# A change to a kernel

A Trainium2 kernel in raw Bass. Each change is traced through the code before it is run; then its result is given, and at the end why.

## The inputs

From the reference program:

~~~python
D_MODEL = 2048
BATCH = 1
SEQ = 256
DEPTH = 1
CHUNK = 64
D_MIX = D_MODEL
D_A = D_MIX // 2
D_B = D_MIX - D_A
GROUP_DIM = 64
N_GROUPS_A = D_A // GROUP_DIM
N_GROUPS_B = D_B // GROUP_DIM
CONV_A_WIDTH = 3
CONV_B_WIDTH = 31
D_IN = 3 * D_A + 2 * D_B
D_FF = 4 * D_MODEL
EPS = 1e-6
HEAD_DIM = 128
H_A = 4
H_B = 6
H_C = 6
N_HEADS = H_A + H_B + H_C
H_SOFT = H_B + H_C
MIX_WIDTH = N_HEADS * HEAD_DIM
N_BRANCH = 3
D_FF_2 = -(-(8 * D_MODEL) // (3 * 256)) * 256
Q_BLOCK = 128
MOBA_BLOCK = 256
MOBA_TOPK = 3
MOBA_Q_CHUNK = 32
DILATIONS = ((128, 1), (512, 4), (2048, 16))
BAND_BLOCK = 128
N_BUCKETS = 32
MAX_DISTANCE = 2048
RMS_EPS = 1e-6
NEG_INF = -1e30
_drawn_inputs = setup_inputs
def setup_inputs(seed=0):
    out = dict(first_inputs(seed))
    for name, value in second_inputs(seed + 1).items():
        if name != "x":
            out[name + "_2"] = value
    return out
def setup_inputs(seed=0):
    import zlib
    import numpy as np
    out = dict(_drawn_inputs(seed))
    spreads = {}
    factors = {'ln_b_gain': 5.358,
     'ln_b_bias': 6.458,
     'mix_post_gain': 3.519,
     'mlp_pre_gain': 4.043,
     'mlp_post_gain': 4.452,
     'g_mix_2': 8.0,
     'q_gain_2': 8.0,
     'k_gain_2': 8.0,
     'g_ffn_2': 6.31}
    for name, (base, spread) in spreads.items():
        noise = np.random.default_rng([zlib.crc32(name.encode()), seed]).standard_normal(out[name].shape)
        drawn = base * np.exp(spread * noise) if base else spread * noise
        out[name] = __import__('jax').numpy.asarray(drawn.astype(out[name].dtype))
    for name, factor in factors.items():
        out[name] = (out[name] * factor).astype(out[name].dtype)
    return out
~~~

## The kernel

This version passes the check below. Parts that the changes do not touch are left out, as marked.

~~~python
from contextlib import ExitStack
import concourse.bass as bass
import numpy as np
from concourse import mybir
F32 = mybir.dt.float32
F32R = mybir.dt.float32r
U16 = mybir.dt.uint16
ACT = mybir.ActivationFunctionType
ALU = mybir.AluOpType
AX = mybir.AxisListType
P = 128
D = 2048
S = 256
TT = S // P
W = 512
NCH = D // W
RING = 4
KS = 2
KT = D // P
SPU = KT // KS
EPS = 1e-6
D_A = D // 2
K_A, K_B = 3, 31
CT = D_A // P
DIRECT = tuple(k for k in range(K_B) if k % 3 == 0)
SCALED = tuple((half, k) for half in range(2) for k in range(K_B) if k % 3)
PAIRS = len(SCALED) // 2
HALF_PAIRS = PAIRS // 2
SUM_RING, ADD_RING = 4, 3
FF1 = 4 * D
FF2 = 5632
NH = 16
H_STICK, H_BLOCK, H_DIL = 4, 6, 6
H_SOFT = H_BLOCK + H_DIL
QSCALE = float(P) ** -0.5
LINE = 384
G_MIXPRE, G_MLPPRE, G_MIX2, G_FFN2 = 0, 16, 32, 48
G_CBIAS, G_LNG, G_LNB, G_CONVA = 64, 72, 80, 88
G_CONVB = 112
G_QG, G_KG = 360, 372
# ... lines 41 to 44 left out
G_END = G_DN3 + 24
T_IN, T_N1, T_N2, T_ATT, T_FF = 0, 12, 20, 28, 32
S_X, S_YA, S_YB, S_N1, S_MLP, S_N2, S_O, S_M, S_N3, S_FF = 0, 8, 12, 16, 24, 56, 64, 80, 88, 96
K_QK, K_ATT = 8, 24
X_MLP, X_QK, X_M, X_N3, X_FF = 0, 16, 24, 28, 32
IN_COLS = [3 * D_A, 4 * D_A, 3 * D_A + W, 4 * D_A + W, D_A, 2 * D_A, D_A + W, 2 * D_A + W, 0, W]
SSUM = (0, 2, 5, 7, 10, 12, 14)
ATT_SLOTS = (7, 11, 15, 18, 22, 25, 27, 30, 32, 35, 37, 39, 42, 44, 47, 49, 52, 54)
BR_SLOTS = (H_STICK // KS, H_BLOCK // KS, H_DIL // KS)
def build_program(nc, t):
    ctx = ExitStack()
    with ctx:
        base = -(-nc.sbuf_base // 32) * 32
        ctx.enter_context(nc.sbuf_tensor("arena", [P, 207 * 256], F32))
        def at(name, kb, shape, dt=F32):
            return nc.alloc_sbuf_tensor_at(name, shape, dt, offset=base + int(kb * 1024))
        def ps(name, shape):
            return ctx.enter_context(nc.psum_tensor(name, shape, F32))
        def sem(name):
            return ctx.enter_context(nc.semaphore(name))
# ... lines 65 to 67 left out
        a_hi = at("a_hi", 48, [P, KT, S], F32R)
        a_lo = at("a_lo", 64, [P, KT, S], F32R)
# ... lines 70 to 126 left out
        qexp = at("qexp", 205.625, [P, 8, 8])
        qss = at("qss", 205.875, [P, 8])
        qms = at("qms", 205.90625, [P, 8])
        qrs = at("qrs", 205.9375, [P, 8])
        mx = at("mx", 206, [P, 2])
        den = at("den", 206.03125, [P, 2])
        rden = at("rden", 206.0625, [P, 2])
        nmx = at("nmx", 206.09375, [P, 2])
        acc = ps("acc", [P, 2, TT, W])
        tp = ps("tp", [P, 2, W])
        sc = ps("sc", [P, W])
        po = ps("po", [P, W])
        turn_banks = ((tp[:, 0, :], tp[:, 1, :]), (sc[:, :], po[:, :]))
        landed = [sem(f"landed{i}") for i in range(RING)]
        hi_ready = sem("hi_ready")
        lo_ready = sem("lo_ready")
        slot_used = sem("slot_used")
        evacuated = sem("evacuated")
        turned = sem("turned")
        split_hi = sem("split_hi")
        split_lo = sem("split_lo")
        took = sem("took")
        z_ready = sem("z_ready")
        planes_ready = sem("planes_ready")
        planes_turned = sem("planes_turned")
# ... lines 152 to 161 left out
        line_out = sem("line_out")
        consts_in = sem("consts_in")
        bias_in = [sem("bias_in0"), sem("bias_in1")]
        out_stored = sem("out_stored")
        const_set = sem("const_set")
        mean_set = sem("mean_set")
        line_mm = sem("line_mm")
        line_ok = sem("line_ok")
        squared = sem("squared")
        squared_v = sem("squared_v")
        tile_taken = sem("tile_taken")
        h_half = sem("h_half")
        ssum = sem("ssum")
        rs_ok = sem("rs_ok")
        h_ready = sem("h_ready")
        step0 = sem("step0")
        conv = [sem("conv0"), sem("conv1")]
        pair_sum = [sem(f"pair_sum{i}") for i in range(SUM_RING)]
        pair_added = sem("pair_added")
        conv_scaled = sem("conv_scaled")
        conv3 = sem("conv3")
        ya = sem("ya")
        ln_pe = sem("ln_pe")
        ln_fold = sem("ln_fold")
        ln_dve = sem("ln_dve")
# ... lines 187 to 236 left out
        def att_points(u, i):
            slot = (u - U_V) * SPU + i
            return [ATT_SLOTS.index(slot)] if slot in ATT_SLOTS else []
        def tap_weight(c, k):
            return cols[:, G_CONVB + CT * k + c:G_CONVB + CT * k + c + 1]
        def tap_first(engine, c):
            return engine.tensor_scalar(convb[:, c, :], gT[:, c, 0:S], tap_weight(c, 0),
                                        cols[:, G_CBIAS + c:G_CBIAS + c + 1], ALU.mult, ALU.add)
        block = ctx.enter_context(nc.Block())
        @block.sync
        def _(sp):
            def load(s, g, src):
                ring = s % RING
                if g is not None:
                    sp.wait_ge(lo_ready, g - RING + 1)
                sp.dma_start(raw[:, ring, 0:src.shape[1]], src).then_inc(landed[ring], 16)
            def ks(s):
                return slice(KS * s, KS * s + KS)
            def turn_planes(n, stage):
                for tk in range(TT):
                    sp.wait_ge(planes_ready, 2 * n + tk + 1)
                    sp.dma_start(
                        planesT[stage].rearrange("p t k s -> p (t k) s")[:, :, tk * P:(tk + 1) * P],
                        planes[stage][:, tk].rearrange("p t c -> p (t c)"), transpose=True
                    ).then_inc(planes_turned, 16)
            def turn_head(i):
                for n in range(H_STICK, NH):
                    if ATT_SLOTS[n] + 2 * RING + 1 == i:
                        sp.wait_ge(p_parted, n - H_STICK + 1)
                        sp.wait_ge(took, K_ATT + n - H_STICK)
                        sp.dma_start(p_planesT.rearrange("p t (k s) -> p (t k) s", s=P),
                                     p_planes.rearrange("p t c -> p (t c)"), transpose=True
                                     ).then_inc(p_turned, 16)
            def load_xt(s):
                sp.dma_start(xt[:, ks(s), :], t["xT"][:, ks(s), :]).then_inc(xt_in[s], 16)
# ... lines 272 to 360 left out
                for s in range(6):
                    g = G_DN3 + 6 * j + s
                    load(g, g, w_dn2[:, 2 * KT + KS * s:2 * KT + KS * s + KS, j * W:(j + 1) * W])
            for j in range(NCH - 1):
                sp.wait_ge(h_ready, 3 * NCH + j + 1)
                sp.dma_start(out_v[:, :, j], h[:, :, j]).then_inc(out_stored, 16)
            for tk in range(TT):
                sp.wait_ge(h_ready, 4 * NCH + tk)
                sp.dma_start(out_v[:, tk, NCH - 1], h[:, tk, NCH - 1]).then_inc(out_stored, 16)
            sp.wait_ge(out_stored, 16 * (NCH + 1))
        @block.tensor
        def _(pe):
            def slots(g0, u, s_from, s_to, hi, lo, split0=None, n=SPU, k0=0, ring0=0, pair=0):
                if s_from == 0 and not (isinstance(u, int) and u < 2):
                    pe.wait_ge(evacuated, u - 1)
                for s in range(s_from, s_to):
                    if split0 is not None:
                        pe.wait_ge(split_lo, split0 + s + 1)
                    pe.wait_ge(lo_ready, g0 + (s + 1))
                    ring = (ring0 + s) % RING
                    for k in range(KS):
                        kt = k0 + KS * s + k
                        for tk in range(TT):
                            out = acc[:, pair, tk, :]
                            xh, xl = (part[:, kt, tk * P:(tk + 1) * P] for part in (hi, lo))
                            wh, wl = w_hi[:, ring, k, :], w_lo[:, ring, k, :]
                            nc.tensor.matmul(out, xh, wl, start=s == 0 and k == 0, stop=False)
                            nc.tensor.matmul(out, xh, wh, start=False, stop=False)
                            mm = nc.tensor.matmul(out, xl, wh, start=False,
                                                  stop=s == n - 1 and k == KS - 1)
                    mm.then_inc(slot_used, 1)
            def by_tile(g0, s_from, n, ring0, pair):
                for tk in range(TT):
                    for s in range(s_from, n):
                        pe.wait_ge(lo_ready, g0 + (s + 1))
                        for k in range(KS):
                            xh, xl = (part[:, KS * s + k, tk * P:(tk + 1) * P]
# ... lines 398 to 402 left out
                                                  stop=s == n - 1 and k == KS - 1)
                    mm.then_inc(slot_used, 1)
            def turn(src, need, free=None, banks=turn_banks[0], need1=None):
                pe.wait_ge(*need)
                for g in range(2):
                    if g and need1 is not None:
                        pe.wait_ge(*need1)
                    if free is not None:
                        pe.wait_ge(free[0], free[1] + g)
                    for k in range(2):
                        for tk in range(TT):
                            c = (2 * g + k) * P
                            tr = nc.tensor.transpose(
                                banks[g][:, (2 * k + tk) * P:(2 * k + tk + 1) * P],
                                src[:, tk, c:c + P], ident[:, :])
                    tr.then_inc(turned, 1)
            def spin_up():
                pe.wait_ge(mean_set, 1)
                for _ in range(22):
                    nc.tensor.matmul(acc[:, 1, 0, 0:P], mean_w[:, :], mean_w[:, :], start=True,
                                     stop=True)
            def keep_up(u, n):
                pe.wait_ge(evacuated, u - 1)
                for _ in range(n):
                    nc.tensor.matmul(acc[:, 0, 0, :], b_hi[:, 0, 0:P],
                                     b_hi[:, 0:2, :].rearrange("p k s -> p (k s)"), start=True,
                                     stop=True)
            def turn_residual(g, u, n, split0):
                keep_up(u, 16 if n == 0 else 19)
                def chunk(c):
                    free = (split_lo, split0 + 2 * c - 3) if c > 1 else None
                    done = (h_ready, n * NCH + c + 1)
                    if c == 0:
                        turn(h[:, :, 0, :], (h_half, n + 1), None, turn_banks[0], done)
                    else:
                        turn(h[:, :, c, :], done, free, turn_banks[c % 2])
                chunk(0)
                slots(g, u, 0, 1, a_hi, a_lo, split0=split0)
                chunk(1)
                slots(g, u, 1, 2, a_hi, a_lo, split0=split0)
                chunk(2)
                slots(g, u, 2, 4, a_hi, a_lo, split0=split0)
                chunk(3)
                slots(g, u, 4, SPU - 2, a_hi, a_lo, split0=split0)
            spin_up()
            slots(G_IN, 0, 0, SPU, a_hi, a_lo, split0=S_X)
            slots(G_IN + SPU, 1, 0, SPU, a_hi, a_lo, pair=1)
            pe.wait_ge(line_in, 48)
            nc.tensor.matmul(po[0:H_SOFT, 0:LINE], relb[:, :], onehot[:, :], start=True,
                             stop=True).then_inc(line_mm, 1)
            pe.wait_ge(ident_in, 16)
            def in_product(u):
                if u in (2, 4, 6, 8):
                    i = u // 2
                    turn(zz, (z_ready, i), (took, 2 * i - 3) if i > 1 else None)
                elif u in (9, 10):
                    turn(ev[:, u % 2 ^ 1], (evacuated, u), (took, 7) if u == 9 else (ya, 1))
            for u in range(2, 9):
                slots(G_IN + u * SPU, u, 0, 3, a_hi, a_lo, pair=u % 2)
                in_product(u)
                slots(G_IN + u * SPU, u, 3, SPU, a_hi, a_lo, pair=u % 2)
            def last_in(s_from, s_to):
                slots(G_IN + 9 * SPU, 9, s_from, s_to, a_hi, a_lo, pair=1)
            last_in(0, 2)
            in_product(9)
            last_in(2, 7)
            pe.wait_ge(ln_fold, 3)
            nc.tensor.matmul(sc[:, 0:S], mean_w[:, :], fold[:, 0, :], start=True, stop=True
                             ).then_inc(ln_pe, 1)
            last_in(7, SPU)
            def out_slots(j, s_from, s_to, split0=None):
                g = G_OUT + (j // 2) * (2 * SPU) + (j % 2) * RING + (RING if s_from >= RING else 0)
                slots(g, U_OUT + j, s_from, s_to, b_hi, b_lo, split0=split0, pair=j % 2)
            out_slots(0, 0, 1, S_YA)
            in_product(10)
            pe.wait_ge(ln_fold, 6)
            for tk in range(TT):
                mm = nc.tensor.matmul(po[:, tk:tk + 1], fold[:, 0, tk * P:(tk + 1) * P],
# ... lines 481 to 483 left out
            out_slots(0, 2, 3, S_YA)
            pe.wait_ge(ln_dve, 5)
            nc.tensor.matmul(sc[:, S:2 * S], ones[:, :], dg.rearrange("p t q -> p (t q)"),
                             start=True, stop=True).then_inc(ln_pe, 1)
# ... lines 488 to 512 left out
            turn_residual(G_QK, U_QK, 1, S_N2)
            pe.wait_ge(split_lo, S_N2 + SPU)
            for i in range(NCH):
                for p_ in range(2):
# ... lines 517 to 519 left out
            def q_of(n):
                return qkT[:, n, :]
            def k_of(n):
                return qkT[:, NH + n, :]
# ... lines 524 to 561 left out
            for u in range(U_V, U_B0):
                g = G_V + (u - U_V) * SPU
                for s in range(SPU - 2 if u == U_V else 0, SPU):
                    slots(g, u, s, s + 1, a_hi, a_lo, pair=u % 2)
                    for n in att_points(u, s):
                        attend(n)
            def branches(g, u, ring0, pair0):
                s0 = 0
                for b, n in enumerate(BR_SLOTS):
                    slots(g + s0, u + b, 0, n, b_hi, b_lo, n=n, k0=KS * s0, ring0=ring0 + s0,
                          pair=(pair0 + b) % 2)
                    s0 += n
            pe.wait_ge(split_lo, S_O + NH)
            branches(G_B0, U_B0, 0, U_B0 % 2)
            for j in range(1, NCH):
# ... lines 577 to 604 left out
        def _(act):
            def ticks(g0, s_from, s_to, ring0=0):
                for s in range(s_from, s_to):
                    ring = (ring0 + s) % RING
                    if isinstance(g0, int):
                        act.wait_ge(landed[ring], 16 * ((g0 + s) // RING + 1))
                        if g0 + s >= RING:
                            act.wait_ge(slot_used, g0 + s - RING + 1)
                    else:
                        act.wait_ge(landed[ring], g0 * 4 + 16 * (s // RING + 1))
                        act.wait_ge(slot_used, g0 + (s - RING + 1))
                    nc.scalar.activation(w_hi[:, ring], raw[:, ring], ACT.Copy).then_inc(hi_ready, 1)
            def evacuate(pair, used, dst, n=None, func=ACT.Copy):
                act.wait_ge(slot_used, used)
                if n is None:
                    nc.scalar.activation(dst, acc[:, pair], func).then_inc(evacuated, 1)
                    return
                for tk in range(TT):
                    a_ = nc.scalar.activation(dst[:, tk], acc[:, pair, tk], func,
                                              scale=rs[:, n, tk:tk + 1])
                a_.then_inc(evacuated, 1)
            def split(turned0, dst, k0, gain0=None, banks=turn_banks[0]):
                for g in range(2):
                    act.wait_ge(turned, turned0 + (g + 1))
                    if gain0 is None:
                        nc.scalar.activation(dst[:, bass.ds(k0 + 2 * g, 2), :].rearrange(
                            "p k s -> p (k s)"), banks[g], ACT.Copy).then_inc(split_hi, 1)
                        continue
                    for k in range(2):
                        kt = k0 + 2 * g + k
                        a_ = nc.scalar.activation(dst[:, kt, :], banks[g][:, k * S:(k + 1) * S],
                                                  ACT.Copy,
                                                  scale=cols[:, gain0 + kt:gain0 + kt + 1])
                    a_.then_inc(split_hi, 1)
            def join_planes(n, stage, free):
                act.wait_ge(planes_turned, 32 * (n + 1))
                act.wait_ge(*free)
                for q in range(2):
                    nc.scalar.activation(
                        joined[stage][:, 2 * q:2 * q + 2, :].rearrange("p k s -> p (k s)").bitcast(
                            U16).rearrange("p (s t) -> p t s", t=2),
                        planesT[stage][:, :, 2 * q:2 * q + 2, :].rearrange("p t k s -> p t (k s)"),
                        ACT.Copy).then_inc(join_done, 1)
            def round_joined(n, stage, dst, k0, gain0=None):
                for q in range(2):
                    act.wait_ge(join_done, 2 * n + q + 1)
                    if gain0 is None:
                        nc.scalar.activation(dst[:, bass.ds(k0 + 2 * q, 2), :],
                                             joined[stage][:, 2 * q:2 * q + 2, :], ACT.Copy
                                             ).then_inc(split_hi, 1)
                        continue
                    for k in (2 * q, 2 * q + 1):
                        a_ = nc.scalar.activation(dst[:, k0 + k, :], joined[stage][:, k, :],
                                                  ACT.Copy,
                                                  scale=cols[:, gain0 + k0 + k:gain0 + k0 + k + 1])
                    a_.then_inc(split_hi, 1)
            def first_tile_squared(n, src, before):
                act.wait_ge(squared, before - 1)
                nc.scalar.activation(junk[:, 1], src, ACT.Square,
                                     accum_out=ssq[:, n, 0, NCH - 1:NCH]).then_inc(squared, 1)
            def squares(n, c, src, before):
                for tk in range(TT):
                    if not (isinstance(before, int) and before + tk < 2):
                        act.wait_ge(squared, before + (tk - 1))
                    nc.scalar.activation(junk[:, tk], src[:, tk], ACT.Square,
                                         accum_out=ssq[:, n, tk, c:c + 1]).then_inc(squared, 1)
# ... lines 671 to 674 left out
            def xt_hi(s):
                act.wait_ge(xt_in[s], 16)
                for kt in (KS * s, KS * s + 1):
                    a_ = nc.scalar.activation(a_hi[:, kt, :], xt[:, kt, :], ACT.Copy,
                                              scale=cols[:, G_MIXPRE + kt:G_MIXPRE + kt + 1])
                a_.then_inc(split_hi, 1)
            for s in range(SPU):
                if s < RING:
# ... lines 683 to 708 left out
            def evacuate_in(u):
                if u == 0:
                    act.wait_ge(rs_ok, 1)
                if u in (2, 4, 6, 8):
                    act.wait_ge(z_ready, u // 2)
                gates = u in (1, 3)
                evacuate(u % 2, G_IN + (u + 1) * SPU, ev[:, u % 2], 0, ACT.Sigmoid if gates else ACT.Copy)
            def take_product(i):
                dst, pad, c0 = (gT, K_B - 1, 4 * i) if i < 2 else (cvT, K_A - 1, 4 * (i - 2))
                if i in (0, 2):
                    act.wait_ge(const_set, 1)
                for g in range(2):
                    act.wait_ge(turned, T_IN + 2 * i + g + 1)
                    nc.scalar.activation(dst[:, c0 + 2 * g:c0 + 2 * g + 2, pad:pad + S],
                                         tp[:, g, :].rearrange("p (c s) -> p c s", c=2),
                                         ACT.Copy).then_inc(took, 1)
            for u in range(10):
                if u == 0:
# ... lines 727 to 757 left out
                if u >= 8:
                    for g in range(2):
                        act.wait_ge(ya, 2 * (u - 8) + g + 1)
                        k0 = 4 * (u - 8) + 2 * g
                        nc.scalar.activation(b_hi[:, k0:k0 + 2, :], yt[:, g], ACT.Copy
                                             ).then_inc(split_hi, 1)
            ticks(G_OUT, RING + 1, RING + 2)
            for c in range(CT):
# ... lines 766 to 770 left out
                if c % 2:
                    act.wait_ge(ln_act, 2 + c + 1)
                    nc.scalar.activation(b_hi[:, CT + c - 1:CT + c + 1, :], yb[:, c - 1:c + 1, :],
                                         ACT.Copy).then_inc(split_hi, 1)
                if c % 4 == 3:
                    ticks(G_OUT, RING + 2 + c // 4, RING + 3 + c // 4)
# ... lines 777 to 785 left out
                    continue
                if j < 2:
                    act.wait_ge(ya, 4)
                else:
                    act.wait_ge(ev_read, j - 1)
                evacuate(j % 2, g + (3 + j % 2) * RING, ev[:, j % 2])
                act.wait_ge(evacuated, U_OUT + j + 1)
                squares(1, j, ev[:, j % 2], 8 + 2 * j)
            def residual(n, g, turned0, gain0, before):
                ticks(g, 3, 4)
                for c, (a_, b_) in enumerate(((4, 4), (4, 5), (5, 6), (6, 8))):
                    ticks(g, a_, b_)
                    split(turned0 + 2 * c, a_hi, 4 * c, gain0, turn_banks[c % 2])
                for c in range(NCH):
                    squares(n, c, h[:, :, c], before + 2 * c)
            residual(2, G_MLP, T_N1, G_MLPPRE, 15)
            def mlp_block(b, last=False):
                g = G_MLP + b * (2 * NCH * SPU)
                def unit_ticks(v, s_from, s_to):
                    if 1 <= v <= NCH:
                        ticks(g, RING + v * SPU, RING + v * SPU + 3)
                        n = X_MLP + b * NCH + (v - 1)
                        join_planes(n, "ff", (split_lo, S_MLP + b * (2 * NCH) + 2 * (v - 1)))
                        round_joined(n, "ff", b_hi, 4 * (v - 1))
                        s_from = 3
                    ticks(g, RING + v * SPU + s_from, RING + v * SPU + s_to)
# ... lines 812 to 835 left out
            def turn_heads(v):
                join_planes(X_QK + v, "qk", (took, K_QK + 2 * v))
                for q in range(2):
                    act.wait_ge(join_done, 2 * (X_QK + v) + q + 1)
                    for k in range(2):
                        head = 4 * v + 2 * q + k
                        a_ = nc.scalar.activation(qkT[:, head, :], joined["qk"][:, 2 * q + k, :],
                                                  ACT.Copy, scale=qkg[:, head:head + 1])
                    a_.then_inc(took, 1)
# ... lines 845 to 854 left out
            def attend(n):
# ... lines 856 to 858 left out
                if n >= 2:
                    act.wait_ge(valued, n - 1)
                    nc.scalar.activation(b_hi[:, n - 2, :], po[:, 0:S], ACT.Copy).then_inc(split_hi, 1)
                if n < H_STICK:
                    act.wait_ge(scored, n + 1)
# ... lines 864 to 897 left out
            def merge(g, mstep0, z0, pair0):
                s0 = 0
                for b, n in enumerate(BR_SLOTS):
                    ticks(g, RING + s0, RING + s0 + n)
                    s0 += n
                    act.wait_ge(z_ready, z0)
                    if b == 2:
                        act.wait_ge(mstep, mstep0 + 1)
                    p_ = (pair0 + b) % 2
                    evacuate(p_, g + s0, ev[:, p_])
# ... lines 908 to 922 left out
            def turn_mid(c):
                join_planes(X_N3 + c, "mix", (split_lo, S_M + 8 + 2 * c))
                round_joined(X_N3 + c, "mix", a_hi, 4 * c, G_FFN2)
                squares(5, c, h[:, :, c], 38 + 2 * c)
# ... lines 927 to 941 left out
                def join(n):
                    join_planes(X_FF + b * NCH + n, "ff",
                                (split_lo, S_FF + b * (2 * NCH) + 2 * n))
                    round_joined(X_FF + b * NCH + n, "ff", b_hi, 4 * n)
# ... lines 946 to 980 left out
                ff_block(G_FF + b * (3 * NCH * SPU), b, NCH, SPU, False)
            ff_block(G_FF3, 2, 3, 6, True)
        @block.vector
        def _(dve):
            def tick(g0, s, ring0=0):
                ring = (ring0 + s) % RING
                dve.wait_ge(hi_ready, g0 + (s + 1))
                nc.vector.tensor_tensor(w_lo[:, ring], raw[:, ring], w_hi[:, ring].bitcast(F32),
                                        ALU.subtract).then_inc(lo_ready, 1)
            def ticks(g0, s_from, s_to):
                for s in range(s_from, s_to):
                    tick(g0, s)
            def split(split0, hi, lo, k0, gain0=None, banks=turn_banks[0]):
                for g in range(2):
                    dve.wait_ge(split_hi, split0 + (g + 1))
                    if gain0 is None:
                        hi_, lo_ = (x[:, bass.ds(k0 + 2 * g, 2), :].rearrange("p k s -> p (k s)")
                                    for x in (hi, lo))
                        nc.vector.tensor_tensor(lo_, banks[g], hi_.bitcast(F32), ALU.subtract
                                                ).then_inc(split_lo, 1)
                        continue
                    for k in range(2):
                        kt = k0 + 2 * g + k
                        v = nc.vector.scalar_tensor_tensor(
                            lo[:, kt, :], banks[g][:, k * S:(k + 1) * S],
                            cols[:, gain0 + kt:gain0 + kt + 1], hi[:, kt, :].bitcast(F32),
                            ALU.mult, ALU.subtract)
                    v.then_inc(split_lo, 1)
            def part_planes(stage, src, ready):
                dve.wait_ge(*ready)
                for tk in range(TT):
                    nc.vector.tensor_copy(planes[stage][:, tk], src[:, tk].bitcast(U16).rearrange(
                        "p (c t) -> p t c", t=2)).then_inc(planes_ready, 1)
            def split_joined(split0, stage, hi, lo, k0, gain0=None):
                for q in range(2):
                    dve.wait_ge(split_hi, split0 + (q + 1))
                    if gain0 is None:
                        nc.vector.tensor_tensor(lo[:, bass.ds(k0 + 2 * q, 2), :],
                                                joined[stage][:, 2 * q:2 * q + 2, :],
                                                hi[:, bass.ds(k0 + 2 * q, 2), :].bitcast(F32),
                                                ALU.subtract).then_inc(split_lo, 1)
                        continue
                    for k in (2 * q, 2 * q + 1):
                        v = nc.vector.scalar_tensor_tensor(
                            lo[:, k0 + k, :], joined[stage][:, k, :],
                            cols[:, gain0 + k0 + k:gain0 + k0 + k + 1],
                            hi[:, k0 + k, :].bitcast(F32), ALU.mult, ALU.subtract)
                    v.then_inc(split_lo, 1)
            def mean_square(n, count):
                dve.wait_ge(squared, count)
                nc.vector.reduce_sum(ms[:, n, :], ssq[:, n], AX.X).then_inc(ssum, 1)
                dve.wait_ge(ssum, SSUM[n] + 1)
                nc.vector.tensor_scalar(ms[:, n, :], ms[:, n, :], 1.0 / D, EPS, ALU.mult, ALU.add
                                        ).then_inc(ssum, 1)
            def three_chunks(n, count):
                dve.wait_ge(squared, count)
                nc.vector.reduce_sum(ms[:, n, :], ssq[:, n, :, 0:NCH - 1], AX.X).then_inc(ssum, 1)
                dve.wait_ge(ssum, SSUM[n] + 1)
                nc.vector.tensor_scalar(ms[:, n, :], ms[:, n, :], 1.0 / D, EPS, ALU.mult, ALU.add
                                        ).then_inc(ssum, 1)
            def fourth_chunk(n, src, spare, count, count_v):
                nc.vector.scalar_tensor_tensor(spare, src, 1.0, src, ALU.mult, ALU.mult,
                                               accum_out=ssq[:, n, 1, NCH - 1:NCH]
                                               ).then_inc(squared_v, 1)
                dve.wait_ge(squared_v, count_v)
                dve.wait_ge(squared, count)
                dve.wait_ge(ssum, SSUM[n] + 2)
                nc.vector.scalar_tensor_tensor(ms[:, n, :], ssq[:, n, :, NCH - 1], 1.0 / D,
                                               ms[:, n, :], ALU.mult, ALU.add).then_inc(ssum, 1)
            nc.vector.memset(qkg[:, :], 1.0).then_inc(step0, 1)
            dve.wait_ge(pre_in, 16)
            def xt_lo(s):
                dve.wait_ge(split_hi, S_X + s + 1)
                for kt in (KS * s, KS * s + 1):
                    v = nc.vector.scalar_tensor_tensor(
                        a_lo[:, kt, :], xt[:, kt, :], cols[:, G_MIXPRE + kt:G_MIXPRE + kt + 1],
                        a_hi[:, kt, :].bitcast(F32), ALU.mult, ALU.subtract)
                v.then_inc(split_lo, 1)
            for s in range(SPU):
                if s < RING:
# ... lines 1061 to 1099 left out
            def add_pair(p_):
                half_ = p_ // HALF_PAIRS
                dve.wait_ge(conv[half_], direct_done[half_])
                if p_:
                    dve.wait_ge(pair_added, p_)
                dve.wait_ge(pair_sum[p_ % SUM_RING], 16 * (p_ // SUM_RING + 1))
                part = convb[:, 4 * half_:4 * half_ + 4, :]
                nc.vector.tensor_tensor(part, part, tap_sum[p_ % SUM_RING][:, :, :], ALU.add
                                        ).then_inc(pair_added, 1)
                pairs_done[0] = p_ + 1
            direct_done, pairs_done = [0, 0], [0]
            direct, short = taps_direct(), [taps_short(0), taps_short(1)]
            def conv_step(n):
                add = n >= 8 and (n - 8) % 8 in (0, 3, 6) and pairs_done[0] < PAIRS
                if add:
                    add_pair(pairs_done[0])
                for _ in range(1 if add else 3):
                    if sum(direct_done) < 8 * len(DIRECT):
                        next(direct, None)
                    else:
                        next(short[n >= 6 * SPU + 2], None)
            def over_channels(half_, row, op):
                part = convb[:, 4 * half_:4 * half_ + 4, :]
                return nc.vector.tensor_tensor(part, part, row.unsqueeze(1).to_broadcast([P, 4, S]), op)
            def fold_channels(src, done):
                nc.vector.tensor_tensor(fold[:, :, :], src[:, 0:4, :], src[:, 4:8, :], ALU.add
                                        ).then_inc(ln_fold, 1)
                dve.wait_ge(ln_fold, done + 1)
                nc.vector.tensor_tensor(fold[:, 0:2, :], fold[:, 0:2, :], fold[:, 2:4, :], ALU.add
                                        ).then_inc(ln_fold, 1)
                dve.wait_ge(ln_fold, done + 2)
                nc.vector.tensor_tensor(fold[:, 0, :], fold[:, 0, :], fold[:, 1, :], ALU.add
                                        ).then_inc(ln_fold, 1)
            def in_gated(u):
                dve.wait_ge(evacuated, u + 1)
                if u > 1:
                    dve.wait_ge(turned, T_IN + u - 1)
                nc.vector.tensor_tensor(zz[:, :, :], ev[:, 0], ev[:, 1], ALU.mult
                                        ).then_inc(z_ready, 1)
            for u in range(10):
# ... lines 1140 to 1173 left out
                if u >= 8:
                    for g in range(2):
# ... lines 1176 to 1179 left out
                        if u == 9:
                            dve.wait_ge(split_lo, S_YA + g + 1)
                        nc.vector.tensor_tensor(
                            yt[:, g], tp[:, g, :].rearrange("p (c s) -> p c s", c=2),
# ... lines 1184 to 1188 left out
                    for g in range(2):
                        c0 = 4 * (u - 8) + 2 * g
                        dve.wait_ge(split_hi, S_YA + 2 * (u - 8) + g + 1)
                        nc.vector.tensor_tensor(b_lo[:, c0:c0 + 2, :], yt[:, g],
                                                b_hi[:, c0:c0 + 2, :].bitcast(F32), ALU.subtract
                                                ).then_inc(split_lo, 1)
                    if u == 9:
                        dve.wait_ge(ln_pool, 1)
# ... lines 1197 to 1201 left out
            for half_ in range(2):
                over_channels(half_, sc[:, S:2 * S], ALU.mult).then_inc(ln_dve, 1)
            tick(G_OUT, RING + 1)
            for c in range(0, CT, 2):
                dve.wait_ge(split_hi, S_YB + c // 2 + 1)
                nc.vector.tensor_tensor(b_lo[:, CT + c:CT + c + 2, :], yb[:, c:c + 2, :],
                                        b_hi[:, CT + c:CT + c + 2, :].bitcast(F32), ALU.subtract
                                        ).then_inc(split_lo, 1)
                if c % 4 == 2:
                    tick(G_OUT, RING + 2 + c // 4)
# ... lines 1212 to 1227 left out
            def gained(c):
                row = gain[:, c * W:(c + 1) * W].unsqueeze(1).to_broadcast([P, TT, W])
                nc.vector.tensor_tensor(wide[:, :, c], wide[:, :, c], row, ALU.mult
                                        ).then_inc(qstep, 1)
            def residual(n, i, g, split0, gain0, fourth):
                def add(c, q=None):
                    a_, b_ = (0, W) if q is None else (q * S, q * S + S)
                    for tk in range(TT):
                        v = nc.vector.scalar_tensor_tensor(
                            h[:, tk, c, a_:b_], wide[:, tk, c, a_:b_], rs[:, n, tk:tk + 1],
                            h[:, tk, c, a_:b_], ALU.mult, ALU.add)
                    v.then_inc(*((h_half, 1) if q == 0 else (h_ready, 1)))
                def remainder(c):
                    split(split0 + 2 * c, a_hi, a_lo, 4 * c, gain0, turn_banks[c % 2])
                dve.wait_ge(rs_ok, n + 1)
                add(0, 0)
                add(0, 1)
                remainder(0)
                add(1)
                ticks(g, 3, 4)
                add(2)
                remainder(1)
                ticks(g, 4, 5)
                fourth()
                add(3)
                remainder(2)
                ticks(g, 5, 7)
                remainder(3)
                ticks(g, 7, 8)
# ... lines 1257 to 1261 left out
            def out_gained():
                row = gain[:, (NCH - 1) * W:D].unsqueeze(1).to_broadcast([P, TT, W])
                nc.vector.tensor_tensor(wide[:, :, NCH - 1], acc[:, 1], row, ALU.mult
                                        ).then_inc(evacuated, 1)
                dve.wait_ge(evacuated, U_MLP)
            residual(1, 0, G_MLP, S_N1, G_MLPPRE, out_gained)
            mean_square(2, 23)
            def mlp_block(b, last=False):
                g, u = G_MLP + b * (2 * NCH * SPU), U_MLP + b * (2 * NCH)
                def unit_ticks(v, s_from, s_to):
                    if 1 <= v <= NCH:
                        ticks(g, RING + v * SPU, RING + v * SPU + 3)
                        split_joined(S_MLP + b * (2 * NCH) + 2 * (v - 1), "ff", b_hi, b_lo,
                                     4 * (v - 1))
                        s_from = 3
                    ticks(g, RING + v * SPU + s_from, RING + v * SPU + s_to)
# ... lines 1278 to 1316 left out
            def down_gained():
                gained(NCH - 1)
                dve.wait_ge(qstep, NCH)
# ... lines 1320 to 1345 left out
                def step(v):
                    v.then_inc(att_dve, 1)
                def behind(stage, m):
                    dve.wait_ge(att_dve, att_dve_at[stage, m])
# ... lines 1350 to 1461 left out
                def lo_of(n):
                    split_joined(S_FF + b * (2 * NCH) + 2 * n, "ff", b_hi, b_lo, 4 * n)
# ... lines 1464 to 1516 left out
        def _(pool):
            nc.gpsimd.memset(mean_w[:, :], 1.0 / D_A).then_inc(mean_set, 1)
            nc.gpsimd.memset(ones[:, :], 1.0)
            nc.gpsimd.memset(half[:, :], -0.5)
            nc.gpsimd.memset(qexp[:, :, :], -0.5)
            nc.gpsimd.memset(gT[:, :, 0:K_B - 1], 0.0)
            nc.gpsimd.memset(cvT[:, :, 0:K_A - 1], 0.0).then_inc(const_set, 1)
            pool.wait_ge(const_set, 1)
            nc.gpsimd.memset(qexp[:, 0:8:4, :], 0.0).then_inc(const_set, 1)
            def root(n):
                pool.wait_ge(ssum, SSUM[n + 1])
                nc.gpsimd.tensor_tensor(rs[:, n, :], ms[:, n, :], half[:, :], ALU.pow
                                        ).then_inc(rs_ok, 1)
            root(0)
            pool.wait_ge(line_ok, 1)
            pool.dma_start(line_dram, line[:, :]).then_inc(line_out, 16)
            pool.dma_start(gain[:, :], bass.AP(t["mix_post_gain"].tensor, 0, [[0, P], [1, D]])
                           ).then_inc(gain1_in, 16)
            for p_ in range(PAIRS):
                pool.wait_ge(conv_scaled, 2 * p_ + 2)
                pool.dma_start(tap_sum[p_ % SUM_RING][:, :, :], tap_add[p_ % ADD_RING][:, :, :],
                               accum_op=ALU.add).then_inc(pair_sum[p_ % SUM_RING], 16)
            pool.wait_ge(ln_dve, 3)
            nc.gpsimd.tensor_tensor(lnr[:, :], lnv[:, :], half[:, :], ALU.pow).then_inc(ln_pool, 1)
            root(1)
            pool.wait_ge(h_ready, NCH)
            nc.gpsimd.memset(wide[:, :, :, :], 0.0).then_inc(wide_zero, 1)
            pool.dma_start(gain[:, :], bass.AP(t["mlp_post_gain"].tensor, 0, [[0, P], [1, D]])
                           ).then_inc(gain2_in, 16)
            root(2)
            for m in range(H_SOFT):
                pool.wait_ge(evacuated, U_MLP + m + 2)
                pool.wait_ge(line_out, 16 * (m + 1))
                pool.dma_start(t["skew_dram"][m], line_dram[m].unsqueeze(0).to_broadcast([P, LINE])
                               ).then_inc(line_out, 16)
            root(3)
            root(4)
            with pool.Fori(0, NCH) as i:
                for p_ in range(2):
                    pool.wait_ge(qstep, i * 6 + (NCH + 3 * p_ + 3))
                    nc.gpsimd.tensor_tensor(
                        qrs[:, :], qms[:, :],
                        qexp[:, bass.ds(i * 2 + p_, 1), :].rearrange("p u g -> p (u g)"),
                        ALU.pow).then_inc(qpool, 1)
            pool.wait_ge(planes_ready, 2 * X_M)
            pool.dma_start(cnt[:, :], t["cnt"]).then_inc(consts_in, 16)
            pool.dma_start(past[:, :], t["past"]).then_inc(consts_in, 16)
            pool.dma_start(tri[:, :], t["tri"]).then_inc(consts_in, 16)
            pool.wait_ge(line_out, 16 * (H_SOFT + 1))
            for m in range(H_SOFT):
                if m >= 2:
                    pool.wait_ge(att_dve, att_dve_at["logits", H_STICK + m - 2])
                src = bass.AP(t["skew_dram"].tensor, m * P * LINE + P - 1, [[LINE - 1, P], [1, S]])
                pool.dma_start(bias[:, m % 2, :], src).then_inc(bias_in[m % 2], 16)
            root(5)
            pool.wait_ge(split_lo, S_N3 + 8)
            nc.gpsimd.memset(wide[:, :, :, :], 0.0).then_inc(wide_zero, 1)
# ... lines 1574 to 1579 left out
    def patterns(x):
        return ((x >= 0) * 1 * (x <= 128) + ((x >= 0) & (x % 4 == 0)) + ((x >= 0) & (x % 16 == 0)))
# ... lines 1582 to 1589 left out
NAMES = ["x", "w_in", "w_out", "mix_post_gain", "w_up", "w_down", "mlp_post_gain", "w_in_2",
         "w_branch_2", "w_out_2", "w_gu_2", "w_down_2", "rel_bias_2"]
COLUMNS = ["mix_pre_gain", "mlp_pre_gain", "g_mix_2", "g_ffn_2", "conv_b_bias", "ln_b_gain",
           "ln_b_bias", "conv_a_w", "conv_b_w", "q_gain_2", "k_gain_2"]
def laid_out(inputs):
    rows = [np.asarray(inputs[n])[0].reshape(-1, P) for n in COLUMNS]
    x = np.asarray(inputs["x"])[0]
    return {"cols": np.concatenate(rows).T,
            "xT": x.T.reshape(KT, P, S).transpose(1, 0, 2)}
def kernel(**inputs):
# ... lines 1600 to 1603 left out
    for name, value in [*[(n, inputs[n]) for n in NAMES], *laid_out(inputs).items(),
# ... lines 1605 to 1607 left out
        args[name] = nc.dram_tensor(name + "_dram", a.shape, mybir.dt.from_np(a.dtype),
                                    kind="ExternalInput").ap()
    args["out"] = nc.dram_tensor("out_dram", (1, S, D), F32, kind="ExternalOutput").ap()
    args["line_dram"] = nc.dram_tensor("line_dram", (H_SOFT, LINE), F32, kind="Internal").ap()
    args["skew_dram"] = nc.dram_tensor("skew_dram", (H_SOFT, P, LINE), F32, kind="Internal").ap()
# ... lines 1613 to 1616 left out
~~~

## The check

Each version is built for the chip and then run in the instruction-level simulator with its race detector on. The run must end, and the outputs must be finite and agree with the reference within bounds. A version can fail by a data race, a semaphore race, a deadlock, NaN or inf, wrong values, a read of memory that it has not written, or a refusal by the build. The simulator fills memory that was never written with NaN and refuses most reads of bytes that still belong to an earlier tile.

## Change 1, to the kernel above

~~~diff
--- before.py
+++ after.py
@@ -171,6 +171,8 @@
         squared_v = sem("squared_v")
         tile_taken = sem("tile_taken")
         h_half = sem("h_half")
+        row_hi = sem("row_hi")
+        row_lo = sem("row_lo")
         ssum = sem("ssum")
         rs_ok = sem("rs_ok")
         h_ready = sem("h_ready")
@@ -370,15 +372,20 @@
             sp.wait_ge(out_stored, 16 * (NCH + 1))
         @block.tensor
         def _(pe):
-            def slots(g0, u, s_from, s_to, hi, lo, split0=None, n=SPU, k0=0, ring0=0, pair=0):
+            def slots(g0, u, s_from, s_to, hi, lo, split0=None, n=SPU, k0=0, ring0=0, pair=0,
+                      row=None):
                 if s_from == 0 and not (isinstance(u, int) and u < 2):
                     pe.wait_ge(evacuated, u - 1)
                 for s in range(s_from, s_to):
-                    if split0 is not None:
+                    if row is not None:
+                        pe.wait_ge(row_lo, row)
+                    elif split0 is not None:
                         pe.wait_ge(split_lo, split0 + s + 1)
                     pe.wait_ge(lo_ready, g0 + (s + 1))
                     ring = (ring0 + s) % RING
                     for k in range(KS):
+                        if row is not None and k:
+                            pe.wait_ge(split_lo, split0 + 1)
                         kt = k0 + KS * s + k
                         for tk in range(TT):
                             out = acc[:, pair, tk, :]
@@ -437,7 +444,7 @@
                     else:
                         turn(h[:, :, c, :], done, free, turn_banks[c % 2])
                 chunk(0)
-                slots(g, u, 0, 1, a_hi, a_lo, split0=split0)
+                slots(g, u, 0, 1, a_hi, a_lo, split0=split0, row=n + 1)
                 chunk(1)
                 slots(g, u, 1, 2, a_hi, a_lo, split0=split0)
                 chunk(2)
@@ -635,6 +642,8 @@
                         a_ = nc.scalar.activation(dst[:, kt, :], banks[g][:, k * S:(k + 1) * S],
                                                   ACT.Copy,
                                                   scale=cols[:, gain0 + kt:gain0 + kt + 1])
+                        if kt == 0:
+                            a_.then_inc(row_hi, 1)
                     a_.then_inc(split_hi, 1)
             def join_planes(n, stage, free):
                 act.wait_ge(planes_turned, 32 * (n + 1))
@@ -990,9 +999,10 @@
             def ticks(g0, s_from, s_to):
                 for s in range(s_from, s_to):
                     tick(g0, s)
-            def split(split0, hi, lo, k0, gain0=None, banks=turn_banks[0]):
+            def split(split0, hi, lo, k0, gain0=None, banks=turn_banks[0], row=None):
                 for g in range(2):
-                    dve.wait_ge(split_hi, split0 + (g + 1))
+                    if row is None or g:
+                        dve.wait_ge(split_hi, split0 + (g + 1))
                     if gain0 is None:
                         hi_, lo_ = (x[:, bass.ds(k0 + 2 * g, 2), :].rearrange("p k s -> p (k s)")
                                     for x in (hi, lo))
@@ -1001,10 +1011,14 @@
                         continue
                     for k in range(2):
                         kt = k0 + 2 * g + k
+                        if row is not None and g == 0:
+                            dve.wait_ge(*((split_hi, split0 + 1) if k else (row_hi, row)))
                         v = nc.vector.scalar_tensor_tensor(
                             lo[:, kt, :], banks[g][:, k * S:(k + 1) * S],
                             cols[:, gain0 + kt:gain0 + kt + 1], hi[:, kt, :].bitcast(F32),
                             ALU.mult, ALU.subtract)
+                        if row is not None and kt == 0:
+                            v.then_inc(row_lo, 1)
                     v.then_inc(split_lo, 1)
             def part_planes(stage, src, ready):
                 dve.wait_ge(*ready)
@@ -1238,7 +1252,8 @@
                             h[:, tk, c, a_:b_], ALU.mult, ALU.add)
                     v.then_inc(*((h_half, 1) if q == 0 else (h_ready, 1)))
                 def remainder(c):
-                    split(split0 + 2 * c, a_hi, a_lo, 4 * c, gain0, turn_banks[c % 2])
+                    split(split0 + 2 * c, a_hi, a_lo, 4 * c, gain0, turn_banks[c % 2],
+                          None if c else i + 1)
                 dve.wait_ge(rs_ok, n + 1)
                 add(0, 0)
                 add(0, 1)
~~~

### Trace

1. Hunks, in order.
- Two new semaphores, `row_hi` and `row_lo`.
- PE `slots`: new argument `row`. With it, the slot waits `row_lo >= row`, and waits `split_lo >= split0 + 1` before k = 1.
- `turn_residual`: the slot 0 call passes `row=n + 1`.
- ACT `split`: the `kt == 0` activation on the gained path increments `row_hi`. It reads `banks[0][:, 0:256]` and writes `dst[:, 0, :]`.
- DVE `split`: with `row`, group 0 waits `row_hi >= row` before k = 0 and `split_hi >= split0 + 1` before k = 1. The k = 0 op increments `row_lo`.
- DVE `remainder`: passes `i + 1` for c = 0, otherwise None.

2. Do the counts agree on three engines? PE: `turn_residual(G_QK, U_QK, 1, S_N2)` gives row = 2. `keep_up(u, 16 if n == 0 else 19)` and `(h_half, n + 1)` fit n = 0 for the first call, giving row = 1. DVE: `residual(1, 0, G_MLP, ...)` has i = 0, so row = 1. The second DVE call, the first PE call and the second ACT call are left out, so i = 1 for the second residual is not printed. ACT: `residual(2, G_MLP, T_N1, G_MLPPRE, 15)` calls `split(turned0 + 2 * c, a_hi, 4 * c, gain0, ...)`, and kt = 0 arises only at c = 0, g = 0, k = 0. The third norm uses `round_joined`, which has no `row_hi`. `T_N1, T_N2, T_ATT = 12, 20, 28` leaves eight turns per residual, two residuals. So `row_hi` and `row_lo` run 1, then 2, as far as the printed lines go.

3. Can one instruction carry two increments? In ACT `split`, the k = 0 activation takes `row_hi`; after the loop `a_` is the k = 1 activation and takes `split_hi`. In DVE, kt = 0 takes `row_lo` and kt = 1 takes `split_lo`. Each instruction carries one increment of 1, attached to the engine instruction. No operand or shape changes, and no SBUF or PSUM space is added.

4. Is there a cycle? First residual: PE `chunk(0)` waits `h_half >= 1` and `h_ready >= 1`, both raised by `add(0, 0)` and `add(0, 1)` before `remainder(0)` in DVE order. PE raises `turned` to 13 and 14. ACT waits `turned >= 13`, raises `row_hi` to 1, then `split_hi` to 17. DVE waits `row_hi >= 1`, raises `row_lo` to 1, waits `split_hi >= 17`, raises `split_lo` to 17. PE waits `row_lo >= 1`, `lo_ready`, then `split_lo >= 17`. Every new wait is met no later than the old wait it replaces, so nothing blocks for ever.

5. SBUF reads of `a_hi` and `a_lo` by PE in slot 0. `slots(g, u, 0, 1, ...)` runs s = 0 only. At k = 0, kt = 0: the matmuls read `a_hi[:, 0, :]` and `a_lo[:, 0, :]` for tk = 0, 1. `row_lo` fires when the DVE write of `a_lo[:, 0, :]` completes, and that op waited on `row_hi`, which fires when ACT's write of `a_hi[:, 0, :]` completes. At k = 1, `split_lo >= split0 + 1` (17, then 57) covers `a_lo[:, 1, :]`, and through `split_hi` covers `a_hi[:, 1, :]`. Both rows are written before they are read. The writes of `a_lo[:, 0, :]` still follow `turned`, which follows PE's earlier matmuls on `a_lo`.

6. Can a new wait be met by a different increment? `row_hi` has one producer, ACT; `row_lo` has one, DVE. The second `row_hi` increment waits `turned >= 21`, which PE raises long after its `row_lo >= 1` wait, itself after DVE's `row_hi >= 1` wait. The second `row_lo` follows the same chain. Each value names a single increment.

7. PSUM geometry. `tp = ps("tp", [P, 2, W])` in F32 with W = 512: `tp[:, 0, :]` is 512 × 4 = 2048 bytes per partition. The Trainium skill, in "PSUM — Partial Sum Buffer", gives a bank as 2 KiB. `acc` takes 2 × 2 × 2048 = 8192 bytes, `tp` 4096, `sc` 2048, `po` 2048: 16384 bytes, all eight banks. So `tp[:, 0, :]` is exactly one bank. For c = 0, `turn_banks[0]` gives `banks[0] = tp[:, 0, :]`. The slices `banks[g][:, k * S:(k + 1) * S]` are columns 0:256 for k = 0 and 256:512 for k = 1 of that one bank, on all 128 partitions.

8. Who touches `tp[:, 0, :]`, and in what order? ACT group 0 issues A0, reading columns 0:256 and raising `row_hi`, then A1, reading columns 256:512 and raising `split_hi`. There is no wait between A0 and A1. DVE issues V0, reading columns 0:256, and V1, reading columns 256:512.
Before the change, V0 waited `split_hi >= split0 + 1`, which fires when A1 completes, so ACT had left the bank before DVE entered. ACT then moved to `banks[1]`.
After the change, `if row is None or g:` drops that wait for g = 0, and V0 waits only `(row_hi, row)`. Does anything order V0 against A1? A1 waits on no DVE semaphore: its only wait is `turned >= turned0 + 1`, shared with A0. V0's earlier waits (`rs_ok`, `row_hi`) all precede A1's completion. The `split_hi` wait now stands after V0, before V1. Nothing orders the pair.

9. Does that matter for two reads of disjoint columns? The same page of the Trainium skill states that two different engines on one bank and quadrant at once raise `PSUM_COLLISION`, a ScalarE read with a VectorE read included, whether the columns are the same or disjoint, and that colliding readers mostly get wrong data. A1 and V0 are both 128 partitions by 256 columns, so they share all four quadrants. Timing: A1 is next in ACT's queue when A0 completes, and V0 is released by that completion. V0 has only the short `add(0, 1)` ahead of it, whose completion is needed for group 1's transposes, so DVE is normally parked on `row_hi`. The two reads start together. This is an unordered pair in one PSUM bank, at the first residual and again at the second.

10. Remaining PSUM pairs. PE's slot 0 matmuls now start earlier, during V1 and ACT group 1; they write `acc[:, 0, tk, :]`, other banks, guarded by `evacuated >= u - 1`. `chunk(1)` writes `sc` and `po` and follows the `split_lo >= split0 + 1` wait as before. `chunk(2)` rewrites `tp[:, 0, :]` after `split_lo >= split0 + 1` and `tp[:, 1, :]` after `split0 + 2`; these are raised by V1 and group 1's last op, with V0 ahead on the same FIFO queue and `row_lo` already seen. V1 against ACT group 1 is bank `tp[:, 0]` against `tp[:, 1]`. These pairs stay apart.

11. Weighing. Counts, liveness, SBUF ordering and the build hold on the printed lines. One fault remains: ACT's read of `tp[:, 0, 256:512]` and DVE's read of `tp[:, 0, 0:256]` have no order on any schedule, and the new `row_hi` wait is built to overlap them. It is met at the first residual, in `remainder(0)`. The doubt is whether the check flags two reads of disjoint columns in one bank; a PSUM bank conflict is listed among its races. The forecast is a data race, a bank conflict on `tp[:, 0, :]`.

Verdict before the run: it fails with a data race (chance of passing: 27 in 100).

### Result

The version failed with a data race.

~~~text
PsumBankConflict: PSUM bank conflict (core 0): DVE READ(tp) and the earlier Activation READ(tp) both use PSUM bank 4, partitions 0-31, and nothing orders them: the earlier instruction is Activation instruction #360 and engine DVE is only synchronized with Activation instructions through #359.
Prior Instruction I-15089 : ACT Activation out=[dt.float32r@a_hi_52_set+256:[[4096, 128], [1, 256]]] in=[dt.float32@tp_set+256:[[1024, 128], [1, 256]], 0, dt.float32@cols_109_set+17:[[384, 128], [1, 1]], 0] func=ActivationFunctionType.Copy  update:S[split_hi]++1
Current Instruction I-19045 : DVE TensorScalarPtr wait:S[row_hi]>=1 out=[dt.float32r@a_lo_53_set:[[4096, 128], [1, 256]]] in=[dt.float32@tp_set:[[1024, 128], [1, 256]], dt.float32@cols_109_set+16:[[384, 128], [1, 1]], dt.float32@a_hi_52_set:[[4096, 128], [1, 256]]] op0=AluOpType.mult reverse0=False op1=AluOpType.subtract reverse1=False apply_transpose=False is_tensor_scalar_addr=False is_scalar_tensor_tensor=True is_tensor_tensor_scan=False negate_second_output=False  update:S[row_lo]++1
~~~

## Trying a fix

Step 8 found this: Activation #360 is A1 (`tp_set+256`, raising `split_hi`), and the DVE read waiting `row_hi>=1` is V0; bank 4 is `tp[:, 0, :]`. Making A1 wait for V0's `row_lo` orders them while keeping the early row.

~~~diff
--- before.py
+++ after.py
@@ -640,4 +640,6 @@
                     for k in range(2):
                         kt = k0 + 2 * g + k
+                        if kt == 1:
+                            act.wait_ge(row_lo, 1 + (turned0 >= T_N2))
                         a_ = nc.scalar.activation(dst[:, kt, :], banks[g][:, k * S:(k + 1) * S],
                                                   ACT.Copy,
~~~

The bank is now read in the order A0, V0, A1, V1, each handed over by `row_hi`, `row_lo` or `split_hi`. V0 needs only A0 and earlier DVE work, so no cycle appears. PE still starts row 0 on `row_lo`. The risk is the second residual, whose calls are left out: its `turned0` is likely `T_N2` and its `i` likely 1, which makes the count 2. That leaves a small doubt. Chance of passing: 90 in 100.

The patched version passed the check.

The pass confirms that A1 waiting for V0 removes the conflict; the patched version was not run on a chip. The fault is cured, and the row-wise start of PE is kept. A1, and with it ScalarE's group 1, now waits for V0, so their overlap is given up. VectorE's wait before V0 was another place, at the cost of `row_hi`. Of the second residual's calls, the one on PE is printed (`turn_residual(G_QK, U_QK, 1, S_N2)`); those on ScalarE and VectorE are left out, so its `turned0` and `i` were guesses.

## Why change 1 failed

The rule is in the Trainium skill, "PSUM — Partial Sum Buffer": two engines on one bank and quadrant at once collide, two readers of disjoint columns included, and colliding readers mostly get wrong data, so overlapping reads could harm the results on a chip (not run). In the original kernel `dve.wait_ge(split_hi, split0 + (g + 1))` before the group protected these reads.

The trace in hindsight. Step 8 decided it. Step 9's timing argument draws a conclusion that does not follow: `add(0, 1)` "whose completion is needed for group 1's transposes, so DVE is normally parked on `row_hi`". Group 1's transposes do wait for `add(0, 1)`, but `turn` raises `turned` once per group, and group 0's increment waits for `h_half`, not for `add(0, 1)`. So `row_hi` can fire before `add(0, 1)` ends, and neither the parked VectorE nor "The two reads start together" is shown. The missing order holds regardless. The result settles step 11's doubt: the check flags two reads of disjoint columns in one bank. Step 11's clause that a PSUM bank conflict "is listed among its races" is false: the check as printed names a data race and no bank conflict. Step 2 rested partly on left-out calls; the first run's `row_hi>=1` confirms row = 1 on VectorE for the first residual, and the pass of the patched version fits a count of 2 at the second.

To carry over. When a wait is split finer so that one engine reads or writes part of a PSUM tile while another engine may still be using it, compute which 2 KiB bank and which quadrants each slice lies in, and check them against every instruction of the other engine that no wait orders with the access. Disjoint columns and read-only access do not separate two engines within a bank and quadrant.
